# A change to a kernel

A Trainium2 kernel in Tile. Each change is traced through the code before it is run; then its result is given, and at the end why.

## The inputs

From the reference program:

~~~python
D_MODEL = 1024
BATCH = 1
SEQ = 1024
DEPTH = 2
N_MEM = 256
XA_HEADS = 4
XA_HEAD_DIM = D_MODEL // XA_HEADS
GM_CHUNK = 128
GM_INNER = D_MODEL
GM_GROUPS = 8
GM_GROUP_DIM = GM_INNER // GM_GROUPS
RW_HEAD_DIM = 64
RW_HEADS = D_MODEL // RW_HEAD_DIM
RW_DECAY_LORA = max(32, int(round(1.8 * D_MODEL ** 0.5 / 32)) * 32)
RW_AAA_LORA = max(32, int(round(1.8 * D_MODEL ** 0.5 / 32)) * 32)
RW_MV_LORA = max(32, int(round(1.3 * D_MODEL ** 0.5 / 32)) * 32)
RW_GATE_LORA = max(32, int(round(0.6 * D_MODEL ** 0.8 / 32)) * 32)
RW_GN_EPS = 64e-5
NORM_EPS = 1e-12
D_FF = -(-8 * D_MODEL // (3 * 256)) * 256
RMS_EPS = 1e-6
LN_EPS = 1e-5
kernel_name = "gmlp_rwkv7_interleaved_memxattn_sandwich"
_first_inputs = setup_inputs
_narrow_inputs = setup_inputs
~~~

The reference program's inputs, by name, type and shape:

~~~text
x: float32 [1, 1024, 1024]
mem: float32 [1, 256, 1024]
norm_gains: float32 [2, 6, 1024]
mem_norm_gains: float32 [2, 1024]
xa_wq: float32 [2, 1024, 1024]
xa_wkv: float32 [2, 1024, 2048]
xa_wo: float32 [2, 1024, 1024]
ffn_w_in: float32 [2, 1024, 5632]
ffn_w_out: float32 [2, 2816, 1024]
gm_w_in: float32 [1, 1024, 2048]
gm_b_in: float32 [1, 2048]
gm_ln_g: float32 [1, 1024]
gm_ln_b: float32 [1, 1024]
gm_w_s: float32 [1, 8, 128, 128]
gm_b_s: float32 [1, 8, 128]
gm_w_out: float32 [1, 1024, 1024]
rw_mix: float32 [1, 6, 1024]
rw_w_rkv: float32 [1, 3, 1024, 1024]
rw_w0: float32 [1, 1024]
rw_w1: float32 [1, 1024, 64]
rw_w2: float32 [1, 64, 1024]
rw_a0: float32 [1, 1024]
rw_a1: float32 [1, 1024, 64]
rw_a2: float32 [1, 64, 1024]
rw_g1: float32 [1, 1024, 160]
rw_g2: float32 [1, 160, 1024]
rw_k_k: float32 [1, 1024]
rw_k_a: float32 [1, 1024]
rw_r_k: float32 [1, 16, 64]
rw_ln_g: float32 [1, 1024]
rw_ln_b: float32 [1, 1024]
rw_w_o: float32 [1, 1024, 1024]
rw_v0: float32 [0, 1024]
rw_v1: float32 [0, 1024, 32]
rw_v2: float32 [0, 32, 1024]
~~~

## The kernel

This version passes the check below. Parts that the changes do not touch are left out, as marked.

~~~python
from contextlib import ExitStack
import concourse.bass as bass
import concourse.tile as tile
from concourse import mybir
from concourse.masks import make_identity
F32 = mybir.dt.float32
F32R = mybir.dt.float32r
BF16 = mybir.dt.bfloat16
AF = mybir.ActivationFunctionType
ALU = mybir.AluOpType
AX = mybir.AxisListType
PSUM = bass.MemoryType.PSUM
P = 128
S = 1024
D = 1024
KD = D // P
NT = S // P
D_FF = 2816
RMS_EPS = 1e-6
LN_EPS = 1e-5
class Trunk:
    def __init__(self, tc, ctx, I):
# ... lines 23 to 25 left out
        self.const = ep(tc.tile_pool(name="const", bufs=1))
        self.sm = ep(tc.tile_pool(name="sm", bufs=20))
        self.ps = ep(tc.tile_pool(name="ps", bufs=8, space=PSUM))
        self.A = ep(tc.tile_pool(name="A", bufs=32))
        self.ident = self.const.tile([P, P], F32, name="ident")
        make_identity(nc, self.ident)
        self.junk = self.const.tile([P, 512], BF16, name="junk")
        self.ndram = 0
        self.fp32_in = False
        self.tasks = [[], []]
        self.open_main(3, 5, 4)
    def open_main(self, wr, wp, t4, side="right"):
        self.main = ExitStack()
        ep = self.main.enter_context
        self.wr = ep(self.tc.tile_pool(name="wr", bufs=wr, reuse_waits="tile", side=side))
        self.wp = ep(self.tc.tile_pool(name="wp", bufs=wp, reuse_waits="tile", side=side))
        self.t4 = ep(self.tc.tile_pool(name="t4", bufs=t4, reuse_waits="tile", side=side))
        self.gb = ep(self.tc.tile_pool(name="gb", bufs=2, reuse_waits="tile", side=side))
    def close_main(self):
        self.main.close()
    def later(self, task, q=0):
        self.tasks[q].append(task)
    def tick(self, n=1):
        for _ in range(n):
            for q in self.tasks:
                if q:
                    try:
                        next(q[0])
                    except StopIteration:
                        q.pop(0)
    def drain(self, q=None):
        while any(self.tasks) if q is None else self.tasks[q]:
            self.tick()
    def x(self, half):
        while half not in self.xT:
            assert any(self.tasks)
            self.tick()
        return self.xT[half]
    def order(self, n, lead):
        return [(m, 0) for m in range(lead)] + [(m, 1) for m in range(lead)] + [(m, h) for m in range(lead, n) for h in range(2)]
    def a32(self):
        return self.A.tile([P, D], F32, name="a", tag="a")
    def a32r(self):
        return self.A.tile([P, D], F32R, name="a", tag="a")
    def bank(self):
        return self.ps.tile([P, 512], F32, name="ps", tag="ps")
    def small(self, n=1):
        return self.sm.tile([P, n], F32, name="sm", tag="sm")
    def tmp(self):
        return self.t4.tile([P, D], F32, name="t4", tag="t4")
    def dram(self, shape, dtype=F32):
        self.ndram += 1
        return self.tc.dram_tile(shape, dtype, name=f"scr{self.ndram}")
    def split(self, hi, lo, src):
        self.nc.scalar.copy(hi, src)
        self.nc.vector.tensor_sub(lo, src, hi)
    def wsplit(self, dma_pairs):
        nc = self.nc
        raw = self.wr.tile([P, D], F32, name="wr", tag="wr")
        for dst, src in dma_pairs(raw):
            nc.sync.dma_start(dst, src)
        hi = self.wp.tile([P, D], F32R, name="wh", tag="wh")
        lo = self.wp.tile([P, D], F32R, name="wl", tag="wl")
        self.split(hi, lo, raw)
        return hi, lo
    def wcols(self, w, c0):
        def f(raw):
            return [(raw.rearrange("p (k c) -> p k c", k=KD),
                     w[:, c0:c0 + P].rearrange("(k p) c -> p k c", p=P))]
        hi, lo = self.wsplit(f)
        return hi.rearrange("p (k c) -> p k c", k=KD), lo.rearrange("p (k c) -> p k c", k=KD)
    def wrows(self, w, r0, c0=0):
        return self.wsplit(lambda raw: [(raw, w[r0:r0 + P, c0:c0 + D])])
    def mm3(self, out, ah, al, bh, bl, start, stop):
        nc = self.nc
        nc.tensor.matmul(out, lhsT=ah, rhs=bh, start=start, stop=False)
        nc.tensor.matmul(out, lhsT=ah, rhs=bl, start=False, stop=False)
        nc.tensor.matmul(out, lhsT=al, rhs=bh, start=False, stop=stop)
    def wrows2(self, w, r0, c0):
        def f(raw):
            return [(raw.rearrange("p (k c) -> p k c", k=2),
                     w[r0:r0 + 2 * P, c0:c0 + 512].rearrange("(k p) c -> p k c", p=P))]
        hi, lo = self.wsplit(f)
        return hi.rearrange("p (k c) -> p k c", k=2), lo.rearrange("p (k c) -> p k c", k=2)
    def proj_cols(self, w, xT, n=512, rate=1):
        ps = self.bank()
        wh, wl = w
        xh, xl = xT
        for k in range(KD):
            self.mm3(ps[:, :n], wh[:, k, :], wl[:, k, :], xh[k], xl[k], k == 0, k == KD - 1)
            if k % 4 == 3:
                self.tick(rate)
        return ps
    def rows_pass(self, xT, half, w, c0, evac, rate=1):
        xh, xl = xT
        for c in range(2):
            banks = [self.bank() for _ in range(4)]
            for kk in range(KD // 2):
                wh, wl = self.wrows2(w, kk * 2 * P, c0 + c * 512)
                for k2 in range(2):
                    k = 2 * kk + k2
                    for t in range(4):
                        ts_ = slice(t * P, (t + 1) * P)
                        self.mm3(banks[t], xh[k][:, ts_], xl[k][:, ts_], wh[:, k2, :], wl[:, k2, :], k == 0, k == KD - 1)
                    self.tick(rate)
            for t in range(4):
                evac(c, half * 4 + t, banks[t])
    def chunks(self):
        out = []
        for _ in range(2):
            tl = [self.a32r() for _ in range(KD // 2)]
            out.append([tl[k // 2][:, (k % 2) * 512:(k % 2) * 512 + 512] for k in range(KD)])
        return out
# ... lines 139 to 154 left out
    def gain_bc(self, row, g=None):
        if g is None:
            g = self.gb.tile([P, D], F32, name="gb", tag="gb")
        self.nc.sync.dma_start(g, row.partition_broadcast(P))
        return g
    def sumsq(self, ss, src):
        for c in range(2):
            self.nc.scalar.activation(self.junk, src[:, c * 512:c * 512 + 512], AF.Square, accum_out=ss[:, c:c + 1])
    def sums(self, n):
        s = self.small(2 * n)
        return s, s.rearrange("p (c n) -> p c n", c=2)
    def rstd2(self, s, n, scale, eps):
        self.nc.vector.tensor_add(s[:, 0:n], s[:, 0:n], s[:, n:2 * n])
        return self.rstd(s[:, 0:n], scale, eps)
    def turn(self, half, xs):
# ... lines 170 to 174 left out
        else:
            out = self.chunks()
        for k in range(KD):
            ps = self.bank()
# ... lines 179 to 186 left out
    def start(self, x, g):
        self.xT = {}
        def task(half):
# ... lines 190 to 197 left out
            for i in range(4):
# ... lines 199 to 202 left out
                yield
            yield from self.turn(half, xs)
        for half in range(2):
            self.later(task(half))
    def closer(self, gpost_row, xin, xout, gpre_row):
        nc = self.nc
# ... lines 209 to 212 left out
        def close(tiles, hs, s):
            n = len(tiles)
            xr = []
            for t in tiles:
                xr.append(self.tmp())
                nc.sync.dma_start(xr[-1], xin[t * P:(t + 1) * P, :])
            yield
            r = self.rstd2(s, n, 1.0 / D, RMS_EPS)
            yield
            s, s3 = self.sums(n)
            for i, t in enumerate(tiles):
                nc.vector.scalar_tensor_tensor(out=xr[i], in0=hs[i], scalar=r[:, i:i + 1], in1=xr[i], op0=ALU.mult, op1=ALU.add)
                nc.sync.dma_start(xout[t * P:(t + 1) * P, :], xr[i])
                if gpre is not None:
                    self.sumsq(s3[:, :, i], xr[i])
                yield
            if gpre is None:
                return
            r = self.rstd2(s, n, 1.0 / D, RMS_EPS)
            yield
            for i in range(n):
                nc.vector.scalar_tensor_tensor(out=hs[i], in0=xr[i], scalar=r[:, i:i + 1], in1=gpre, op0=ALU.mult, op1=ALU.mult)
            yield
            self.fp32_in = fp32_in
            yield from self.turn(tiles[0] // 4, hs)
        close.gpost, close.follow = gpost, gpre is not None
        return close
    def out_half(self, x, half, w, close, rate=1):
        nc = self.nc
        hs = []
        s, s3 = self.sums(4)
        def evac(c, t, ps):
            i = t % 4
            if c == 0:
                hs.append(self.a32())
            cs = slice(c * 512, c * 512 + 512)
            nc.scalar.activation(self.junk, ps, AF.Square, accum_out=s3[:, c:c + 1, i])
            nc.vector.tensor_mul(hs[i][:, cs], ps, close.gpost[:, cs])
        self.rows_pass(x, half, w, 0, evac, rate)
        return close(range(half * 4, half * 4 + 4), hs, s)
    def out_rows(self, xT, w, close, rate=1):
        task = self.out_half(xT(0), 0, w, close, rate)
        x = xT(1)
        self.later(task)
        self.later(self.out_half(x, 1, w, close, rate))
    def ffn(self, w_in, w_out, mk_close):
        nc = self.nc
# ... lines 260 to 262 left out
        for gi, size in enumerate(sizes):
# ... lines 264 to 287 left out
            for t in range(NT):
# ... lines 289 to 291 left out
                for c in range(2):
# ... lines 293 to 300 left out
                    if last:
                        nc.scalar.activation(self.junk, y[t][:, cs], AF.Square, accum_out=s3[:, c:c + 1, t % n])
                        nc.vector.tensor_mul(y[t][:, cs], y[t][:, cs], close.gpost[:, cs])
                    self.tick()
                if last and t % n == n - 1:
                    self.later(close(range(t - n + 1, t + 1), y[t - n + 1:t + 1], s))
    def params(self, parts):
        nc = self.nc
# ... lines 309 to 316 left out
        out = self.const.tile([P, n], F32, name="pcol")
        nc.vector.tensor_copy(out, ps[:, :n])
        return out
    def gmlp(self, w_in, b_in, ln_b, w_s, b_s, w_out, bu, lng, between, mk_close):
        nc = self.nc
        E = {}
# ... lines 323 to 387 left out
        for half in range(2):
            vs = []
            def evac(c, t, ps):
                cs = slice(c * 512, c * 512 + 512)
                if c == 0:
                    vs.append(self.tmp())
                nc.vector.tensor_add(vs[t % 4][:, cs], ps, bv[:, cs])
            self.rows_pass(self.x(half), half, w_in, D, evac)
            if half == 0:
                between()
                self.later(setup())
            self.later(gate(half, vs))
        prod = [self.chunks(), self.chunks()]
        ws = []
        for m, half in self.order(KD, 4):
            if half == 0:
                ws.append(self.wcols(w_in, m * P))
            ps = self.proj_cols(ws[m], self.x(half))
            while half not in E:
                self.tick()
            nc.scalar.activation(ps, ps, AF.Gelu, bias=bu[:, m:m + 1])
            mixed = E["mixed"]
# ... lines 410 to 448 left out
    def mem_kv(self, mem, wkv):
# ... lines 450 to 453 left out
        for h in range(4):
            kt = self.A.tile([P, 2, 512], F32R, name="a", tag="a")
# ... lines 456 to 461 left out
        for k in range(KD):
            wh, wl = self.wrows(wkv, k * P, D)
            for mt in range(2):
                a = slice(mt * P, (mt + 1) * P)
                for c in range(2):
                    cs = slice(c * 512, c * 512 + 512)
                    self.mm3(banks[mt][c], mk(mh, k)[:, a], mk(ml, k)[:, a], wh[:, cs], wl[:, cs], k == 0, k == KD - 1)
            self.tick()
        for mt in range(2):
            vt = [self.A.tile([P, 4, 256], F32R, name="a", tag="a") for _ in range(2)]
# ... lines 472 to 476 left out
    def xattn(self, kv, wq, wo, mk_close):
        nc = self.nc
        q, ws = [], []
        for m, half in self.order(KD, 4):
# ... lines 481 to 484 left out
            nc.scalar.copy(q[m][:, half * 512:half * 512 + 512], ps)
        self.drain()
        oc = [[[], []], [[], []]]
        scale = 1.0 / 16.0
        def load(half, h):
            kvh, kvl = self.a32r(), self.a32r()
            nc.gpsimd.dma_start(kvh, kv[h, :, 0])
            nc.gpsimd.dma_start(kvl, kv[h, :, 1])
            qh, ql = self.a32r(), self.a32r()
            for dt in range(2):
                ds = slice(dt * 512, dt * 512 + 512)
                self.split(qh[:, ds], ql[:, ds], q[2 * h + dt][:, half * 512:half * 512 + 512])
            return {"kv": (kvh, kvl), "q": (qh, ql)}
# ... lines 498 to 518 left out
        def turn(T, tp):
            if tp == 0:
                T["pt"] = [self.a32r().rearrange("p (m t) -> p m t", m=2) for _ in range(2)]
            p = T["p"][:, tp * 512:tp * 512 + 512]
            pt = self.bank()
            for mc in range(2):
                for i in range(2):
                    nc.tensor.transpose(pt[:, mc * 256 + i * P:mc * 256 + (i + 1) * P],
                                        p[:, i * 256 + mc * P:i * 256 + (mc + 1) * P], self.ident)
            ds = slice(tp * 256, tp * 256 + 256)
            self.split(T["pt"][0][:, :, ds], T["pt"][1][:, :, ds], pt.rearrange("p (m t) -> p m t", m=2))
# ... lines 530 to 559 left out
        for _ in heads(0):
            pass
        self.later(heads(1))
        def xT(half):
            if half == 1:
                self.drain()
            return oc[half]
        self.out_rows(xT, wo, mk_close(), 2)
    def rwkv_consts(self, pool):
        nc = self.nc
        self.mask = pool.tile([P, 2, 1, 64], F32, name="mask")
        nc.gpsimd.memset(self.mask, 1.0)
        for r in (0, 64):
            for c, base in ((0, -1), (1, 0)):
                v = self.mask[r:r + 64, c, 0, :]
                nc.gpsimd.affine_select(out=v, in_=v, pattern=[[1, 64]], base=base, channel_multiplier=-1,
                                        compare_op=ALU.is_ge, fill=0.0)
        self.chunk_on = pool.tile([P, 512], BF16, name="chunk_on")
        nc.gpsimd.memset(self.chunk_on, 1.0)
        nc.gpsimd.memset(self.chunk_on.rearrange("p (c t) -> p c t", t=64)[:, :, 0:1], 0.0)
# ... lines 580 to 593 left out
    def shifted(self, out, half, i, C):
        xh, xl = [], []
        for kk in range(KD // 2):
            for x, y in zip((xh, xl), self.mixed(half, i, kk, C)):
                x += [y[:, :512], y[:, 512:]]
            yield
        out[half] = xh, xl
    def lora_in(self, w, c0, n, reps):
        m = reps * n
        def f(raw):
            v = raw[:, 0:KD * m].rearrange("p (k c) -> p k c", k=KD)
            return [(v[:, :, r * n:r * n + n], w[:, c0:c0 + n].rearrange("(k p) c -> p k c", p=P)) for r in range(reps)]
        nc = self.nc
        raw = self.wr.tile([P, D], F32, name="wr", tag="wr")
        for dst, src in f(raw):
            nc.sync.dma_start(dst, src)
        hi = self.wp.tile([P, D], F32R, name="wh", tag="wh")
        lo = self.wp.tile([P, D], F32R, name="wl", tag="wl")
        self.split(hi[:, :KD * m], lo[:, :KD * m], raw[:, :KD * m])
        return [x[:, :KD * m].rearrange("p (k c) -> p k c", k=KD) for x in (hi, lo)]
    def lora_stack(self, w, r0, n):
        nc = self.nc
        raw = self.wr.tile([P, D], F32, name="wr", tag="wr")
        for r in range(2):
            nc.sync.dma_start(raw[r * n:r * n + n, :], w[r0:r0 + n, :])
        st = self.a32r()
        nc.scalar.copy(st[0:2 * n, :], raw[0:2 * n, :])
        nc.vector.tensor_sub(st[n:2 * n, :], raw[n:2 * n, :], st[n:2 * n, :])
        return st
# ... lines 623 to 646 left out
    def rwkv_keys(self, W, C, d, half, x):
# ... lines 648 to 650 left out
        for m in range(KD):
# ... lines 652 to 658 left out
            nc.sync.dma_start(d["k"][m, :, sl], kt[:, :512])
        self.later(self.rwkv_norms(ssb, d["rn"][:, sl]))
    def rwkv_norms(self, ssb, rn):
        nc = self.nc
# ... lines 663 to 678 left out
    def rwkv_cols(self, w, d, half, x, rate=1):
        nc = self.nc
        for m in range(KD):
            rt = self.tmp()[:, :512]
            ps = self.proj_cols(self.wcols(w, m * P), x, rate=rate)
            nc.scalar.copy(rt, ps)
            nc.sync.dma_start(d[m, :, half * 512:half * 512 + 512], rt)
    def rwkv_rows(self, w, d, half, x):
        nc = self.nc
        vs = []
        def evac(c, t, ps):
            if c == 0:
                vs.append(self.tmp())
            v = vs[t % 4]
            nc.scalar.copy(v[:, c * 512:c * 512 + 512], ps)
            if c == 1:
                nc.sync.dma_start(d[t * P:(t + 1) * P, :], v)
        self.rows_pass(x, half, w, 0, evac)
    def rwkv_project(self, W, C, filler, before_last, D_):
# ... lines 698 to 702 left out
        self.sel = self.const.tile([P, 2], F32, name="sel")
# ... lines 704 to 706 left out
        def lora(i, w1, w2, func, out):
            w = self.lora_in(W[w1], 0, 64, 2)
            th, tl = self.a32r(), self.a32r()
            for half in range(2):
                yield from self.lora_mid(half, i, C, [(w, 64, 2, func, th, tl)])
            st = self.lora_stack(W[w2], 0, 64)
            for m in range(KD):
# ... lines 714 to 721 left out
        def decay(m, sl, ps):
            o = self.tmp()[:, :512]
            nc.scalar.activation(o, ps, AF.Sigmoid, bias=C["w0"][:, m:m + 1])
            nc.sync.dma_start(d["sig"][m, :, sl], o)
# ... lines 726 to 739 left out
        G = {}
        def gate():
            wA = self.lora_in(W["g1"], 0, P, 1)
            wB = self.lora_in(W["g1"], P, 32, 2)
            gt = G["t"] = [self.a32r() for _ in range(4)]
            for half in range(2):
                yield from self.lora_mid(half, 5, C, [(wA, P, 1, AF.Sigmoid, gt[0], gt[1]), (wB, 32, 2, AF.Sigmoid, gt[2], gt[3])])
        xs = [{}, {}, {}]
        units = [(j, half) for j in range(3) for half in range(2)]
        mixes = (1, 2, 0)
        others = {0: lora(3, "w1", "w2", AF.Tanh, decay), 2: lora(4, "a1", "a2", None, rate), 3: gate()}
        def first():
            while 0 not in self.xT:
                yield
            yield from self.shifted(xs[0], 0, 1, C)
        self.later(first(), 1)
        filler()
        for u, (j, half) in enumerate(units):
            if u + 1 < len(units):
                j2, h2 = units[u + 1]
                self.later(self.shifted(xs[j2], h2, mixes[j2], C))
            if u in others:
                self.later(others[u], 1)
            while half not in xs[j]:
                self.tick()
            x = xs[j].pop(half)
            if u == 5:
                self.drain()
                self.hF = None
                before_last()
# ... lines 770 to 775 left out
        def gate_out():
# ... lines 777 to 779 left out
            for m in range(KD):
# ... lines 781 to 789 left out
                nc.sync.dma_start(d["g"][m], o)
                self.tick(2)
        return d, gate_out
    def rwkv_prep(self, R, B, pi, p, half, d, C):
        nc = self.nc
        T = B["T"][pi] = {}
        sl = slice(half * 512, half * 512 + 512)
        ck = lambda x: x.rearrange("p (c t) -> p c t", t=64)
        tt = lambda: R["tt"].tile([P, 512], F32, name="tt", tag="tt")
        ld = {}
        for n in ("sig", "kkn", "b", "km", "r"):
            ld[n] = R["ld"].tile([P, 512], F32, name="ld", tag="ld")
# ... lines 802 to 816 left out
        T["D"] = R["D"].tile([P, 9], F32, name="D", tag="D")
# ... lines 818 to 820 left out
        AR = T["AR"] = self.A.tile([P, 8, 2, 64], F32, name="ar", tag="a")
        trans = lambda shape: R["bk"].tile(shape, F32, name="bk", tag="bk") if "bk" in R else self.A.tile(shape, F32, name="bk", tag="a")
        BK = trans([P, 8, 2, 64])
# ... lines 824 to 833 left out
        T["bo"] = R["D"].tile([P, 8], F32, name="bo", tag="bo")
        nc.scalar.copy(T["bo"], pb[:, 0:8])
        GA = trans([P, 2, 8, 64])
        T["GR"] = self.A.tile([P, 2, 8, 64], F32, name="gr", tag="a")
        T["BT"] = self.A.tile([P, 8, P], F32, name="bt", tag="a")
# ... lines 839 to 859 left out
        UV = T["UV"] = self.A.tile([P, 8, 2, 64], F32, name="uv", tag="a")
# ... lines 861 to 867 left out
                    nc.tensor.matmul(ps[0:64, o:o + 64], lhsT=GA[64:128, h, q * 4 + c, :], rhs=UV[64:128, q * 4 + c, h, :], start=True, stop=True)
            nc.scalar.copy(UV[0:64, q * 4:q * 4 + 4].rearrange("i c h v -> i c (h v)"), ps[0:64].rearrange("i (c n) -> i c n", c=4))
            yield
    def rwkv_batch(self):
        return {"T": [None] * 4,
                "D1": self.dram([2, 4, 2, 8, 32, 32]),
                "D2": self.dram([2, 4, 2, 8, 32, 32]),
                "D3": self.dram([4, 32, 2, 8, 32]), "D4": self.dram([4, 32, 2, 8, 32])}
    def rwkv_solve(self, R, B):
        nc = self.nc
        fl = lambda x: x.rearrange("b p h c i t -> (b p h c) (i t)")
        A = R["inv"].tile([P, 32, 32], F32, name="invA", tag="invA")
        nc.sync.dma_start(A.rearrange("p i t -> p (i t)"), fl(B["D1"]))
        Z = R["inv"].tile([P, 32, 32], F32, name="invZ", tag="invZ")
        nc.gpsimd.memset(Z, 0.0)
        nc.gpsimd.memset(Z.rearrange("p i t -> p (i t)")[:, 0:1024:33], 1.0)
        yield
        pend = None
        for i in range(31):
            for t in range(i + 1, min(i + 3, 32)):
                nc.vector.scalar_tensor_tensor(out=Z[:, 0:i + 1, t], in0=Z[:, 0:i + 1, i], scalar=A[:, i, t:t + 1], in1=Z[:, 0:i + 1, t],
                                               op0=ALU.mult, op1=ALU.add)
            if pend:
                nc.vector.tensor_add(pend[0], pend[0], pend[1])
                pend = None
            n = 29 - i
            if n > 0:
                pr = R["inv"].tile([P, 256], F32, name="invP", tag="invP", bufs=3)[:, 0:(i + 1) * n].rearrange("p (j t) -> p j t", j=i + 1)
                nc.gpsimd.tensor_mul(pr, Z[:, 0:i + 1, i:i + 1].broadcast_to([P, i + 1, n]),
                                     A[:, i:i + 1, i + 3:32].broadcast_to([P, i + 1, n]))
                pend = Z[:, 0:i + 1, i + 3:32], pr
            yield
        X = R["inv"].tile([64, 32, 32], F32, name="invX", tag="invA")
        nc.gpsimd.tensor_copy(X, Z[0:64].rearrange("p j t -> p t j"))
        nc.sync.dma_start(fl(B["D2"]), Z.rearrange("p i t -> p (i t)"))
        for p in range(4):
            nc.sync.dma_start(B["D3"][p].rearrange("i h c t -> (h c) i t"), X[p * 16:p * 16 + 16])
        yield
    def rwkv_merge(self, R, B):
        nc = self.nc
        Ts = B["T"]
        x1 = R["inv"].tile([P, 2, 2, 8, 32], F32, name="x1", tag="invA")
        for i, n in enumerate(("D3", "D4")):
            nc.sync.dma_start(x1[:, i].rearrange("i h c t -> i (h c t)"), B[n].rearrange("p i h c t -> (p i) (h c t)"))
        for pi, T in enumerate(Ts):
            T["Z"] = R["Z"][pi // 2][64 * (pi % 2):64 * (pi % 2) + 64]
            for bl in range(2):
                s = slice(bl * 32, bl * 32 + 32)
                nc.sync.dma_start(T["Z"].rearrange("p h c t -> p (h c) t")[s, :, s], B["D2"][bl, pi].rearrange("h c i t -> i (h c) t"))
        yield
        tt = R["inv"].tile([P, 2, 512], F32, name="x1t", tag="invZ")
        tt = [tt[:, i] for i in range(2)]
        for pi, T in enumerate(Ts):
            r0 = 64 * (pi % 2)
            hi = slice(r0 + 32, r0 + 64)
            p1 = self.bank()
            ps = slice(pi * 32, pi * 32 + 32)
            for h in range(2):
                for c in range(8):
                    o = (h * 8 + c) * 32
                    nc.tensor.matmul(p1[hi, o:o + 32], lhsT=x1[ps, 1, h, c, :], rhs=x1[ps, 0, h, c, :], start=True, stop=True,
                                     tile_position=(pi * 32, r0 + 32))
            nc.scalar.copy(tt[pi // 2][hi, :], p1[hi, :])
            yield
        for pi, T in enumerate(Ts):
            r0 = 64 * (pi % 2)
            lo, hi = slice(r0, r0 + 32), slice(r0 + 32, r0 + 64)
            zt = R["Z"][pi // 2]
            p2 = self.bank()
            for h in range(2):
                for c in range(8):
                    o = (h * 8 + c) * 32
                    nc.tensor.matmul(p2[lo, o:o + 32], lhsT=tt[pi // 2][hi, o:o + 32], rhs=zt[hi, h, c, 32:64], start=True, stop=True,
                                     tile_position=(r0 + 32, r0))
            nc.scalar.copy(zt[lo, :, :, 32:64], p2[lo, :].rearrange("p (h c t) -> p h c t", h=2, c=8))
            yield
    def rwkv_chunks(self, R, B, ps_, half, states):
        nc = self.nc
        Ts = B["T"]
        for pi, p in enumerate(ps_):
            if half == 0:
                states[p] = [R["st"].tile([P, P], F32, name="s", tag=f"s{p}", bufs=2) for _ in range(2)]
                for x in states[p]:
                    nc.gpsimd.memset(x, 0.0)
            else:
                s0, s1 = states[p]
                nc.scalar.activation(s1, s0, AF.Copy, scale=Ts[pi]["D"][:, 8:9])
                states[p] = [s1, s0]
        for c in range(8):
            for pi, p in enumerate(ps_):
                T = Ts[pi]
                AR, UV, Z, BT, GR = T["AR"], T["UV"], T["Z"], T["BT"], T["GR"]
                zr = slice(64 * (pi % 2), 64 * (pi % 2) + 64)
                bk = self.bank()
                rhs, u, sp = bk[zr, 0:128], bk[0:64, 128:256], bk[:, 256:320]
                s0, s1 = states[p]
                first, last = half == 0 and c == 0, half == 1 and c == 7
                rs = R["st"].tile([P, P], F32, name="rs", tag="rs", bufs=4)
                uvc = UV[0:64, c].rearrange("i h v -> i (h v)")
                if first:
                    nc.scalar.copy(rs[zr, :], uvc)
                else:
                    nc.tensor.matmul(rhs, lhsT=AR[:, c, 0, :], rhs=s0, start=True, stop=True)
                    nc.vector.tensor_add(rs[zr, :], rhs, uvc)
                for h in range(2):
                    ho = slice(h * 64, h * 64 + 64)
                    nc.tensor.matmul(u[:, ho], lhsT=Z[:, h, c, :], rhs=rs[zr, ho], start=True, stop=True)
                nc.scalar.copy(uvc, u)
                if not last:
                    for h in range(2):
                        hs = slice(h * 64, h * 64 + 64)
                        nc.tensor.matmul(sp[hs, :], lhsT=BT[:, c, hs], rhs=UV[:, c, h, :], start=True, stop=True)
                to = slice((c % 2) * 64, (c % 2) * 64 + 64)
                yo = bk[to, 320:448]
                if not first:
                    nc.tensor.matmul(yo, lhsT=AR[:, c, 1, :], rhs=s0, start=True, stop=False)
                for h in range(2):
                    nc.tensor.matmul(yo[:, h * 64:h * 64 + 64], lhsT=GR[:, h, c, :], rhs=UV[:, c, h, :], start=first, stop=first or h == 1)
                if not last:
                    dc = T["D"][:, c:c + 1]
                    if first:
                        for h in range(2):
                            hs = slice(h * 64, h * 64 + 64)
                            nc.vector.tensor_scalar_mul(s1[hs, hs], sp[hs, :], dc[hs, :])
                    else:
                        ds = R["st"].tile([P, P], F32, name="ds", tag="ds", bufs=3)
                        nc.scalar.activation(ds, s0, AF.Copy, scale=dc)
                        for h in range(2):
                            hs = slice(h * 64, h * 64 + 64)
                            nc.vector.scalar_tensor_tensor(out=s1[hs, hs], in0=sp[hs, :], scalar=dc[hs, :], in1=ds[hs, hs], op0=ALU.mult, op1=ALU.add)
                nc.scalar.copy(AR[to, c - c % 2].rearrange("i a v -> i (a v)"), yo)
                states[p] = [s1, s0]
                yield
    def rwkv_post(self, R, B, pi, p, half, d, C):
        nc = self.nc
        T = B["T"][pi]
        sl = slice(half * 512, half * 512 + 512)
        last = half == 1 and p >= 4
        ld = lambda n: self.a32()[:, :512] if last else R["po"].tile([P, 512], F32, name=n, tag="po")
        eng = nc.vector if last else nc.gpsimd
        vt, yc = ld("vt"), ld("yc")
        nc.sync.dma_start(vt.rearrange("p (t c) -> p t c", t=4), d["v"][sl, p * P:(p + 1) * P].rearrange("(t p) c -> p t c", p=P))
        yv = T["AR"].rearrange("p (j q) a t -> p j q (a t)", q=2)[:, :, 0, :].rearrange("p j (h v) -> p j h v", h=2)
        mu = self.small(8)
        nc.vector.tensor_reduce(mu.rearrange("p (j h) -> p j h", h=2), yv, axis=AX.X, op=ALU.add)
        nc.vector.tensor_scalar_mul(mu, mu, 1.0 / 64)
        y4 = lambda x: x.rearrange("p (j h v) -> p j h v", j=4, h=2)
        bc = lambda x: x.rearrange("p (j h o) -> p j h o", h=2, o=1).broadcast_to([P, 4, 2, 64])
        eng.tensor_tensor(out=y4(yc), in0=yv, in1=bc(mu), op=ALU.subtract)
        nc.gpsimd.tensor_mul(y4(vt), y4(vt), bc(T["bo"]))
        B["T"][pi] = None
        sq = self.bank()
        nc.scalar.activation(sq, yc, AF.Square)
        yield
        yield
        ss = self.small(8)
        nc.vector.tensor_reduce(ss, sq.rearrange("p (c v) -> p c v", c=8), axis=AX.X, op=ALU.add)
        r = self.rstd(ss, 1.0 / 64, 64e-5)
        nc.gpsimd.tensor_mul(y4(yc), y4(yc), bc(r))
        g = ld("g")
        nc.sync.dma_start(g, d["g"][p, :, sl])
        yield
        yield
        ps = self.bank()
        for t in range(4):
            nc.tensor.transpose(ps[:, t * P:(t + 1) * P], yc[:, t * P:(t + 1) * P], self.ident)
        z = yc
        nc.scalar.activation(z, ps, AF.Identity, scale=C["ln_g"][:, p:p + 1], bias=C["ln_b"][:, p:p + 1])
        pv = self.bank()
        for t in range(4):
            nc.tensor.transpose(pv[:, t * P:(t + 1) * P], vt[:, t * P:(t + 1) * P], self.ident)
        nc.vector.tensor_add(z, z, pv)
        eng.tensor_mul(z, z, g)
        nc.sync.dma_start(d["z"][p, :, sl], z)
        yield
    def rwkv(self, W, C, filler, mk_close):
        nc = self.nc
        batches = [(ps_, half) for half in range(2) for ps_ in ((0, 1, 2, 3), (4, 5, 6, 7))]
        B = [self.rwkv_batch() for _ in batches]
        R, states = {}, {}
        left, top, right = ExitStack(), ExitStack(), ExitStack()
        def pools(stack, side, *nb):
            for n, bufs in nb:
                R[n] = stack.enter_context(self.tc.tile_pool(name="r" + n, bufs=bufs, reuse_waits="tile", side=side))
        def stagger(gens, lag):
            gens = list(gens)
            done = [False] * len(gens)
            n = 0
            while not all(done):
                for i, g in enumerate(gens):
                    if n >= i * lag and not done[i]:
                        try:
                            next(g)
                        except StopIteration:
                            done[i] = True
                n += 1
                yield
        def prep(b):
            return stagger([self.rwkv_prep(R, B[b], pi, p, batches[b][1], D_[0], C) for pi, p in enumerate(batches[b][0])], 6)
        def chunks(b):
            yield from self.rwkv_merge(R, B[b])
            yield from self.rwkv_chunks(R, B[b], *batches[b], states)
        def post(b):
            return stagger([self.rwkv_post(R, B[b], pi, p, batches[b][1], D_[0], C) for pi, p in enumerate(batches[b][0])], 1 if b == 3 else 5)
        def run(*gens, rate=1):
            for g in gens:
                for _ in g:
                    self.tick(rate)
        def gated(half):
            xh, xl = self.chunks()
            for k in range(KD):
                t = R["ld"].tile([P, 512], F32, name="zt", tag="ld")
                nc.sync.dma_start(t, D_[0]["z"][k, :, half * 512:half * 512 + 512])
                self.split(xh[k], xl[k], t)
            return xh, xl
        D_ = []
        def before_last():
            self.close_main()
            pools(left, "left", ("inv", 1), ("D", 8))
            self.rwkv_consts(left.enter_context(self.tc.tile_pool(name="rconst", bufs=1, reuse_waits="tile", side="left")))
            pools(left, "left", ("ld", 7))
            pools(top, "left", ("tt", 4))
            self.open_main(2, 3, 2)
            self.later(prep(0))
        d, gate_out = self.rwkv_project(W, C, filler, before_last, D_)
        self.drain()
        self.later(self.rwkv_solve(R, B[0]))
        gate_out()
        self.close_main()
        pools(top, "left", ("bk", 4))
        pools(right, "right", ("z", 1), ("st", 1), ("po", 3))
        R["Z"] = [R["z"].tile([P, 2, 8, 64], F32, name=f"z{i}", tag=f"z{i}") for i in range(2)]
        for z in R["Z"]:
            nc.gpsimd.memset(z[32:64, :, :, 0:32], 0.0)
            nc.gpsimd.memset(z[96:128, :, :, 0:32], 0.0)
        p1 = prep(1)
        while any(self.tasks):
            next(p1)
            self.tick(2)
        self.later(p1)
        run(chunks(0))
        self.drain()
        self.later(self.rwkv_solve(R, B[1]))
        self.later(post(0), 1)
        run(prep(2))
        self.drain()
        self.later(self.rwkv_solve(R, B[2]))
        run(chunks(1))
        self.drain()
        self.later(post(1), 1)
        self.later(prep(3))
        run(chunks(2))
        self.drain()
        top.close()
        self.open_main(2, 2, 1, "left")
        self.later(self.rwkv_solve(R, B[3]))
        self.later(post(2), 1)
        gain, tmp = self.gain_bc, self.tmp
        self.gain_bc = lambda row: gain(row, self.a32())
        self.tmp = self.a32
        close = mk_close()
        x = gated(0)
        first = self.out_half(x, 0, W["o"], close, 2)
        self.drain()
        self.later(first, 1)
        run(chunks(3))
        self.drain()
        run(post(3))
        x = gated(1)
        self.gain_bc, self.tmp = gain, tmp
        self.close_main()
        right.close()
        left.close()
        self.open_main(3, 5, 4)
        self.later(self.out_half(x, 1, W["o"], close))
    def rwkv_params(self, cols):
        nc = self.nc
        C = {"mix": cols[:, 0:48]}
        for i, n in enumerate(("w0", "a0", "k_k", "k_a", "r_k", "ln_g", "ln_b")):
            C[n] = cols[:, 48 + 8 * i:56 + 8 * i]
        C["omm"] = self.const.tile([P, 48], F32, name="omm")
        nc.vector.tensor_scalar(C["omm"], C["mix"], -1.0, 1.0, op0=ALU.mult, op1=ALU.add)
        C["omka"] = self.const.tile([P, KD], F32, name="omka")
        nc.vector.tensor_scalar(C["omka"], C["k_a"], -1.0, 1.0, op0=ALU.mult, op1=ALU.add)
        return C
def trunk(tc, ctx, I, out):
    T = Trunk(tc, ctx, I)
    ng = I["norm_gains"]
    rows = lambda a: a.rearrange("(m p) -> m p", p=P)
    cols = T.params([rows(I["gm_b_in"][0][:D]), rows(I["gm_ln_g"][0]), I["rw_mix"][0].rearrange("i (m p) -> (i m) p", p=P)]
                    + [rows(I["rw_" + n][0]) for n in ("w0", "a0", "k_k", "k_a")]
                    + [rows(I["rw_r_k"][0].rearrange("h n -> (h n)"))]
                    + [rows(I["rw_" + n][0]) for n in ("ln_g", "ln_b")])
    C = T.rwkv_params(cols[:, 16:])
    W = {"rkv": I["rw_w_rkv"][0], "o": I["rw_w_o"][0]}
    for n in ("w1", "w2", "a1", "a2", "g1", "g2"):
        W[n] = I["rw_" + n][0]
    xs = [I["x"][0]] + [T.dram([S, D]) for _ in range(5)] + [out[0]]
    gains = [ng[i, j] for i in range(2) for j in range(6)] + [None]
    def mk(n):
        def f():
            T.fp32_in = n == 2
            if n == 2:
                mem_in(1)
            return T.closer(gains[2 * n + 1], xs[n], xs[n + 1], gains[2 * n + 2])
        return f
    T.start(xs[0], T.gain_bc(gains[0]))
    kvs = []
    mem = {}
    def mem_in(i):
        mem[i] = []
        T.later(T.mem_in(I["mem"][0], I["mem_norm_gains"][i], mem[i]), i)
    def mem_kv(i):
        while not mem[i]:
            T.tick()
        kvs.append(T.mem_kv(mem[i], I["xa_wkv"][i]))
    for i in range(2):
        if i == 0:
            mem_in(0)
            T.gmlp(I["gm_w_in"][0], I["gm_b_in"][0], I["gm_ln_b"][0], I["gm_w_s"][0], I["gm_b_s"][0], I["gm_w_out"][0],
                   cols[:, 0:8], cols[:, 8:16], lambda: mem_kv(0), mk(0))
        else:
            T.rwkv(W, C, lambda: mem_kv(1), mk(3))
        T.xattn(kvs[i], I["xa_wq"][i], I["xa_wo"][i], mk(3 * i + 1))
        T.ffn(I["ffn_w_in"][i], I["ffn_w_out"][i], mk(3 * i + 2))
    T.drain()
    T.close_main()
_INS = ["x", "mem", "norm_gains", "mem_norm_gains", "xa_wq", "xa_wkv", "xa_wo", "ffn_w_in", "ffn_w_out",
        "gm_w_in", "gm_b_in", "gm_ln_g", "gm_ln_b", "gm_w_s", "gm_b_s", "gm_w_out",
        "rw_mix", "rw_w_rkv", "rw_w0", "rw_w1", "rw_w2", "rw_a0", "rw_a1", "rw_a2", "rw_g1", "rw_g2",
        "rw_k_k", "rw_k_a", "rw_r_k", "rw_ln_g", "rw_ln_b", "rw_w_o"]
def kernel(**inputs):
    import numpy as np
    import concourse.bacc as bacc
    from concourse.bass_utils import run_bass_kernel_spmd
    nc = bacc.Bacc("TRN2", target_bir_lowering=False, num_devices=1)
    arrays, I = {}, {}
    for name in _INS:
        a = np.ascontiguousarray(inputs[name])
        arrays[f"in_{name}"] = a
        I[name] = nc.dram_tensor(f"in_{name}", a.shape, mybir.dt.from_np(a.dtype), kind="ExternalInput").ap()
    out = nc.dram_tensor("out", (1, S, D), F32, kind="ExternalOutput").ap()
    with tile.TileContext(nc, schedule_with_timeline_sim=True) as tc, ExitStack() as ctx:
        trunk(tc, ctx, I, out)
    r = run_bass_kernel_spmd(nc, [arrays], core_ids=[0])
    return r.results[0]["out"]
~~~

## The check

Each version is built for the chip and then run in the instruction-level simulator with its race detector on. The run must end, and the outputs must be finite and agree with the reference within bounds. A version can fail by a data race, a semaphore race, a deadlock, NaN or inf, wrong values, a read of memory that it has not written, or a refusal by the build. The simulator fills memory that was never written with NaN and refuses most reads of bytes that still belong to an earlier tile. Tile gives a tile its slot at its first write; tiles of one tag take their slots in the order in which the code first writes them, while other ready work may be reordered; a deadlock over slots is found when the kernel is built.

## Change 1, to the kernel above

~~~diff
--- before.py
+++ after.py
@@ -1065,7 +1065,6 @@
         def prep(b):
             return stagger([self.rwkv_prep(R, B[b], pi, p, batches[b][1], D_[0], C) for pi, p in enumerate(batches[b][0])], 6)
         def chunks(b):
-            yield from self.rwkv_merge(R, B[b])
             yield from self.rwkv_chunks(R, B[b], *batches[b], states)
         def post(b):
             return stagger([self.rwkv_post(R, B[b], pi, p, batches[b][1], D_[0], C) for pi, p in enumerate(batches[b][0])], 1 if b == 3 else 5)
@@ -1100,27 +1099,23 @@
         for z in R["Z"]:
             nc.gpsimd.memset(z[32:64, :, :, 0:32], 0.0)
             nc.gpsimd.memset(z[96:128, :, :, 0:32], 0.0)
-        p1 = prep(1)
-        while any(self.tasks):
-            next(p1)
-            self.tick(2)
-        self.later(p1)
+        self.later(prep(1))
+        run(self.rwkv_merge(R, B[0]))
         run(chunks(0))
         self.drain()
-        self.later(self.rwkv_solve(R, B[1]))
+        run(self.rwkv_solve(R, B[1]))
         self.later(post(0), 1)
         run(prep(2))
         self.drain()
-        self.later(self.rwkv_solve(R, B[2]))
-        run(chunks(1))
-        self.drain()
+        run(self.rwkv_merge(R, B[1]), self.rwkv_solve(R, B[2]), chunks(1))
+        run(self.rwkv_merge(R, B[2]))
         self.later(post(1), 1)
         self.later(prep(3))
         run(chunks(2))
         self.drain()
         top.close()
         self.open_main(2, 2, 1, "left")
-        self.later(self.rwkv_solve(R, B[3]))
+        run(self.rwkv_solve(R, B[3]))
         self.later(post(2), 1)
         gain, tmp = self.gain_bc, self.tmp
         self.gain_bc = lambda row: gain(row, self.a32())
@@ -1130,7 +1125,7 @@
         first = self.out_half(x, 0, W["o"], close, 2)
         self.drain()
         self.later(first, 1)
-        run(chunks(3))
+        run(self.rwkv_merge(R, B[3]), chunks(3))
         self.drain()
         run(post(3))
         x = gated(1)
~~~

### Trace

1. The diff, hunk by hunk.
   - `chunks(b)` no longer begins with `yield from self.rwkv_merge(R, B[b])`. That touches the callers' order, `R["Z"]`, tags `invA` and `invZ`, and the DRAM scratch `D2`, `D3`, `D4`.
   - After the `R["Z"]` memsets, the loop `while any(self.tasks): next(p1); self.tick(2)` goes. `self.later(prep(1))` and `run(self.rwkv_merge(R, B[0]))` take its place.
   - `rwkv_solve(R, B[1])` becomes a direct `run`.
   - `rwkv_solve(R, B[2])` becomes a direct `run` between merge 1 and chunks 1. A `drain()` goes, and merge 2 is run before `post(1)` and `prep(3)` are queued.
   - `rwkv_solve(R, B[3])` becomes a direct `run`, and merge 3 is put before `chunks(3)`.
   No shape, semaphore or pool size changes.

2. Merge 1 and solve 1. After `run(chunks(0))` comes `self.drain()`, which finishes `prep(1)` in queue 0. Then `run(self.rwkv_solve(R, B[1]))` exhausts its generator: one yield after setup, 31 in the `for i in range(31)` loop, one at the end. Its `D2` and `D3` writes are therefore traced well before `self.rwkv_merge(R, B[1])`. Closed for batch 1.

3. Merge 1 followed by solve 2 shares tags `invA` and `invZ`, one buffer each. `run(*gens)` takes the generators one after another, so `x1` and `tt` have had their last accesses when the `A` and `Z` of solve 2 are first written. Does solve 2 have its `D1`? `run(prep(2))` and `drain()` precede it; the lines of prep that write `D1` are left out, but all of prep is traced by then. No slot cycle appears.

4. Merge 2 overwrites `R["Z"]` right after `chunks(1)`. All reads `lhsT=Z[:, h, c, :]` of `chunks(1)` are traced earlier, so Tile orders the new DMAs into `T["Z"]` behind them. The upper 32 columns of the low rows are rewritten by `nc.scalar.copy(zt[lo, :, :, 32:64], ...)`. The zero quadrants from the memsets are not touched: the two DMAs write only `[s, :, s]`. Closed.

5. The removed `drain()` after `chunks(1)`. Could `post(0)` still be in queue 1? The `drain()` after `run(prep(2))` empties both queues, and nothing is queued before `post(1)`. `prep(3)` and `post(1)` are queued in the same relative order as before, and the `drain()` before `top.close()` remains. Closed by that earlier drain.

6. Solve 3 and merge 3. `prep(3)` ends by the drain before `top.close()`. Solve 3 uses only `R["inv"]`, a pool of `left`, which is still open. `out_half` and the drain follow, then `run(self.rwkv_merge(R, B[3]), chunks(3))`. Producer before consumer again.

7. Batch 0 is different: its solve is not run directly. The unchanged lines are:
   `self.later(self.rwkv_solve(R, B[0]))`, `gate_out()`, `self.close_main()`.
   The `drain()` before them leaves the queues empty, so the solve is the only task. How far does `gate_out` carry it? The printed part has `for m in range(KD):` with `self.tick(2)` once per `m`: 8 × 2 = 16 advances. Parts of `gate_out` are left out, so further ticks there cannot be excluded.

8. Count of the solve. Advance 1 stops at the yield after the `Z` memsets. Advances 2 to 32 do i = 0 to 30. Advance 33 writes `X`, `D2` and `D3`; advance 34 ends the generator. With 16 advances the last trip done is i = 14, and i = 15 is next. Seventeen more advances are needed before `nc.sync.dma_start(fl(B["D2"]), ...)` and the four `D3` stores are traced. The old loop closed this gap: it ticked until no task was left, and only then came `chunks(0)` with its merge.

9. In the new code `self.later(prep(1))` queues behind the unfinished solve and advances nothing. `run(self.rwkv_merge(R, B[0]))` makes its first `next` before any tick. That first part traces
   `nc.sync.dma_start(x1[:, i]..., B[n]...)` for `D3` and `D4`, and eight loads of `B["D2"][bl, pi]` into `T["Z"]`.
   Who has written those bytes? `D2` and `D3` come from `self.dram(...)`, created in `rwkv_batch`. The only printed stores to them are in advance 33 of the solve, and names of other tiles cannot supply them. The lines of prep that are left out may write `D1` and `D4`; no printed line shows a store of theirs to `D2` or `D3`.

10. Could Tile still put the store first? It builds its dependencies from the order of traced accesses. The read of `D2` is traced first, so the later store becomes a write after read and must wait for the load. The schedule cannot repair it: the loads fetch memory never written on every schedule.

11. Is a slot deadlock met earlier? `x1` has tag `invA` and waits for the release of solve 0's `A`, whose last reads are at i = 30. Those reads need no merge result. `X` then waits for `x1`, whose readers are the `p1` matmuls on four of eight banks; these do not need `tt`. `tt` waits for `Z`, which waits for the copy into `X` and the `D2` store. The chain is A, x1, X, Z, tt: it has no return edge. The question of a hang closes with that.

12. The later path: nine yields of merge bring nine ticks, so the solve stands near 25 advances, and its tail is traced during `chunks(0)`. The stale or NaN contents of `T["Z"]` enter `nc.tensor.matmul(u[:, ho], lhsT=Z[:, h, c, :], ...)` and would reach all later states of pairs 0 to 3.

13. Weighing. Batches 1 to 3 are ordered correctly. Batch 0 loses the loop that completed its solve, so merge 0 reads `D2` and `D3` before their first write, certain on every schedule if the hidden lines of `gate_out` add no large number of ticks. The first event is the read of scratch memory that has never been written; NaN downstream is the consequence and the nearest alternative. The forecast is a failure by a read of unwritten memory.

Verdict before the run: it reads memory that it has not written, or goes out of bounds (chance of passing: 13 in 100).

### Result

The version produced NaN or inf.

~~~text
NonfiniteError: scr8_9465 has 16384 nan elements, 100%
~~~

## Trying a fix

Step 9 found this. The 16384 elements are 2 × 8 × 32 × 32, one `B["D2"][bl, pi]`, so `scr8` is likely batch 0's `D2`. The repair must finish solve 0 before `run(self.rwkv_merge(R, B[0]))`; draining before `self.later(prep(1))` keeps `prep(1)` queued beside the merge.

~~~diff
--- before.py
+++ after.py
@@ -1100,4 +1100,5 @@
             nc.gpsimd.memset(z[32:64, :, :, 0:32], 0.0)
             nc.gpsimd.memset(z[96:128, :, :, 0:32], 0.0)
+        self.drain()
         self.later(prep(1))
         run(self.rwkv_merge(R, B[0]))
~~~

The queue holds only solve 0 there, so the drain traces its `D2` store and four `D3` stores before merge 0 loads them. Batches 1 to 3 already solve before merging. `prep(1)` now starts later and interleaves differently with merge 0 and `chunks(0)` over the eight `ps` banks and the 32 slots of `A`; a slot deadlock hidden so far is the main remaining risk, a small one, since both batches' four `A` tiles per pair total 32. Chance of passing: 87 in 100.

The patched version passed the check.

The run confirms that finishing solve 0 before merge 0 cures the fault in the simulator; the patched version was not run on a chip. Its "`prep(1)` now starts later" holds against the kernel above, where `prep(1)` advanced beside the solve, but not against the failing version: there it waited behind the solve's tail, so it now starts sooner against merge 0. The count of 32 `A` tiles and the statement that the queue holds only solve 0 rest in part on left-out lines of prep and `gate_out`. Given up is only that tail's interleaving with merge 0 and `chunks(0)`. The drain could also stand right after `gate_out()`.

## Why change 1 failed

The rule comes from the code and from Tile's dependency tracking: `self.later` only queues a generator, and Tile orders accesses as they are traced, so a load traced before its store never waits for it. The removed loop `while any(self.tasks)` had protected these lines by ticking until the queue was empty. A chip would be harmed too: the loads would fetch whatever HBM held, and `T["Z"]` would be wrong.

The trace in hindsight. The outcome was reached by the right cause, and steps 7 to 9 decided it. The recount agrees: 31 trips, 16 printed advances ending after i = 14, 17 more needed. Step 13 and the verdict named the wrong kind of failure: the run was reported as NaN, which step 13 gave only as the nearest alternative, because here the simulator had filled this unwritten float32 DRAM scratch with NaN, and the load met it. Steps 7 to 9 rested on left-out lines of `gate_out` and of prep; the result settles that no hidden tick finished the solve in time and no hidden line filled the memory reported. The doubt about a slot cycle in step 11 is settled as far as the build goes, since the run reached the NaN report. The patched version passed, which bears out the ordering of batches 1 to 3 as well.

To carry over. When a change removes or moves whatever advances queued generators, or moves their consumer, count the advances each queued producer still needs and check that every store is traced before the load that needs its bytes.
